# A change to a kernel

A Trainium2 kernel in Tile. Each change is traced through the code before it is run; then its result is given, and at the end why.

## The inputs

From the reference program:

~~~python
D_MODEL = 2048
BATCH = 1
SEQ = 512
DEPTH = 1
DEC_BATCH = 1
DEC_SEQ = 256
PAST_LEN = 128
SSM_WIDTH = 1024
SSM_GROUP = 16
SSM_GROUPS = SSM_WIDTH // SSM_GROUP
SSM_STATE = 64
ATT_HEADS = 4
ATT_HEAD_DIM = 128
ATT_V_DIM = 2 * ATT_HEAD_DIM
ATT_QK_WIDTH = ATT_HEADS * 2 * ATT_HEAD_DIM
ATT_WIDTH = ATT_HEADS * ATT_V_DIM
Q_BLOCK = 128
NUM_BUCKETS = 32
MAX_DISTANCE = 128
PLE_DIM = 256
IN_WIDTH = 2 * SSM_WIDTH + 2 * ATT_QK_WIDTH + 2 * ATT_WIDTH + 2 * D_MODEL
EPS = 1e-6
kernel_name = "hybrid_s5_diffattn_encoder"
_first_inputs = setup_inputs
_narrow_inputs = setup_inputs
~~~

The reference program's inputs, by name, type and shape:

~~~text
x_prompt: float32 [1, 512, 2048]
x_sample: float32 [1, 256, 2048]
p_prompt: float32 [1, 1, 512, 256]
p_sample: float32 [1, 1, 256, 256]
rel_bias: float32 [32, 4]
norm_g: float32 [1, 2048]
w_in: float32 [1, 2048, 10240]
ssm_lambda_re: float32 [1, 2, 64, 64]
ssm_lambda_im: float32 [1, 2, 64, 64]
ssm_log_dt: float32 [1, 2, 64]
ssm_b_re: float32 [1, 2, 64, 64, 16]
ssm_b_im: float32 [1, 2, 64, 64, 16]
ssm_c_re: float32 [1, 2, 64, 16, 64]
ssm_c_im: float32 [1, 2, 64, 16, 64]
ssm_d: float32 [1, 1024]
glu_w: float32 [1, 1024, 1024]
glu_b: float32 [1, 1024]
lam_q1: float32 [1, 128]
lam_k1: float32 [1, 128]
lam_q2: float32 [1, 128]
lam_k2: float32 [1, 128]
subln_g: float32 [1, 256]
w_branch_s: float32 [1, 1024, 2048]
w_branch_a: float32 [1, 1024, 2048]
w_out: float32 [1, 2048, 2048]
ple_norm_g: float32 [1, 2048]
ple_gate_w: float32 [1, 2048, 2048]
ple_proj_w: float32 [1, 256, 2048]
final_g: float32 [2048]
~~~

## The kernel

This version passes the check below. Parts that the changes do not touch are left out, as marked.

~~~python
from collections import deque
from contextlib import ExitStack
import numpy as np
import concourse.bass as bass
from concourse import mybir
F32 = mybir.dt.float32
F32R = mybir.dt.float32r
I32 = mybir.dt.int32
AF = mybir.ActivationFunctionType
ALU = mybir.AluOpType
T = 768
NT = 6
HT = 384
D = 2048
EPS = 1e-6
G = 64
LA = 4
SEQS = ((0, 64), (64, 32))
class Lane:
    def __init__(self):
        self.q = deque()
    def add(self, gen):
        self.q.append(gen)
    def adv(self, part):
        while self.q:
            try:
                next(self.q[0])
                return
            except StopIteration:
                self.q.popleft()
                if part == "P":
                    return
def build(tc, d, dbg=None):
    nc = tc.nc
    es = ExitStack()
    with es:
        es.enter_context(tc.manual_schedule())
        _build(tc, nc, d, es, dbg)
def _build(tc, nc, d, es, dbg):
    SB = dict(reuse_waits="tile")
    cp = es.enter_context(tc.tile_pool(name="const", bufs=1, side="right"))
    wp = es.enter_context(tc.tile_pool(name="wst", bufs=3, side="right"))
    ar = es.enter_context(tc.tile_pool(name="arena", bufs=1, side="right"))
    stp = es.enter_context(tc.tile_pool(name="stage", bufs=3, side="right"))
    sm = es.enter_context(tc.tile_pool(name="small", bufs=4, side="right"))
    ps = es.enter_context(tc.tile_pool(name="ps", bufs=1, space=bass.MemoryType.PSUM))
    dr = es.enter_context(tc.tile_pool(name="dr", bufs=1, space=bass.MemoryType.DRAM))
    def act(out, in_, func=AF.Copy, **kw):
        return nc.scalar.activation(out=out, in_=in_, func=func, **kw)
    def tt(out, a, b, op):
        return nc.vector.tensor_tensor(out=out, in0=a, in1=b, op=op)
    def ts(out, a, s1, s2=None, op0=ALU.mult, op1=None):
        if op1 is None:
            return nc.vector.tensor_scalar(out=out, in0=a, scalar1=s1, scalar2=None, op0=op0)
        return nc.vector.tensor_scalar(out=out, in0=a, scalar1=s1, scalar2=s2, op0=op0, op1=op1)
    def stt(out, a, s, b, op0, op1):
        return nc.vector.scalar_tensor_tensor(out=out, in0=a, scalar=s, in1=b, op0=op0, op1=op1)
    def mm(out, lhsT, rhs, start, stop, **kw):
        return nc.tensor.matmul(out, lhsT, rhs, start=start, stop=stop, **kw)
    def bank(i, name):
        return ps.tile([128, 512], F32, tag=f"b{i}", name=name)
    def dma(out, in_):
        return nc.sync.dma_start(out=out, in_=in_)
    M, A_, S_ = ALU.mult, ALU.add, ALU.subtract
    def split(h, l, x):
        act(h, x)
        tt(l, x, h.bitcast(F32), S_)
    lanes = []
    slot = [0]
    pend = []
    def later(fn, n=1):
        pend.append((slot[0] + n, fn))
    def slot_e():
        slot[0] += 1
        due = [f for s, f in pend if s <= slot[0]]
        pend[:] = [(s, f) for s, f in pend if s > slot[0]]
        for f in due:
            f()
        for ln in lanes:
            ln.adv("E")
    def slot_p():
        for ln in lanes:
            ln.adv("P")
    def flush():
        for _, f in pend:
            f()
        pend.clear()
    def cload(name, shape, eng=None):
        t = cp.tile(list(shape), F32, name="c_" + name)
        nc.scalar.dma_start(out=t, in_=d[name])
        return t
# ... lines 92 to 99 left out
    mhalf = cp.tile([128, NT], F32, name="mhalf")
    nc.vector.memset(mhalf, -0.5)
    def rsqrt_mean(out, ss, n):
        m = sm.tile(list(ss.shape), F32, tag="rsm", name="rsm")
        ts(m, ss, 1.0 / n, EPS, M, A_)
        nc.gpsimd.tensor_tensor(out=out, in0=m, in1=mhalf[:, :ss.shape[1]], op=ALU.pow)
    def dram(name, shape):
        return dr.tile(list(shape), F32, name="d_" + name)
    dsx = dram("sx", (1024, T))
    dsz = dram("sz", (1024, T))
# ... lines 110 to 112 left out
    dyr = dram("yr", (1024, T))
    dy = dram("y", (1024, T))
    dysz = dram("ysz", (1024, T))
# ... lines 116 to 121 left out
    def next_banks(n):
        r = [(rot[0] + i) % rot[1] for i in range(n)]
        rot[0] = (rot[0] + n) % rot[1]
        return r
    pieces = []
    raws, halves = {}, {}
    def wload(j):
        if j < len(pieces):
            blk, pi = pieces[j]
            r = wp.tile([128, 1024], F32, tag="raw", name=f"raw{j}")
            dma(r, blk.pieces[pi])
            raws[j] = r
    def wsplit(j):
        if j < len(pieces):
            r = raws.pop(j)
            h = wp.tile([128, 1024], F32R, tag="wh", name=f"wh{j}")
            l = wp.tile([128, 1024], F32R, tag="wl", name=f"wl{j}")
            split(h, l, r)
            halves[j] = (h, l)
    HALVES = ((0, HT), (HT, T))
    def diag(items, *stages):
        for i in range(len(items) + len(stages) - 1):
            for k, f in enumerate(stages):
                if 0 <= i - k < len(items):
                    f(*items[i - k])
    class Feat:
        def __init__(self, wname, blk, K, xs, evac, rngs=HALVES, pre=None, post=None):
            n = K // 8
            self.pieces = [d[wname][blk * n + i] for i in range(n)]
            self.K, self.xs, self.evac, self.rngs = K, xs, evac, rngs
            self.pre, self.post, self.wait = pre, post, 0
        def begin(self):
            self.acc = [bank(b, "acc")[:, :r[1] - r[0]] for b, r in zip(next_banks(len(self.rngs)), self.rngs)]
        def mms(self, pi, sub, wh, wl):
            xh, xl = self.xs
            for kk in range(4 * sub, 4 * sub + 4):
                k = pi * 8 + kk
                w = slice(kk * 128, kk * 128 + 128)
                for i, (ww, xx) in enumerate(((wl, xh), (wh, xl), (wh, xh))):
                    for acc, (lo, hi) in zip(self.acc, self.rngs):
                        mm(acc, ww[:, w], xx[k][:, lo:hi], start=(k == 0 and i == 0),
                           stop=(k == self.K - 1 and i == 2))
        def end(self):
            self.evac([(slice(*r), a) for a, r in zip(self.acc, self.rngs)])
    class Proj:
        def __init__(self, wname, i, xs, evac):
            self.pieces = [d[wname][i]]
            self.i, self.xs, self.evac = i, xs, evac
            self.pre = self.post = None
            self.wait = 0
        def begin(self):
            pass
        def mms(self, pi, sub, wh, wl):
            xh, xl = self.xs
            for b in (2 * sub, 2 * sub + 1):
                acc = [bank(i, "acc") for i in next_banks(2)]
                for k in range(2):
                    w = slice((2 * b + k) * 128, (2 * b + k + 1) * 128)
                    for i, (ww, xx) in enumerate(((wl, xh), (wh, xl), (wh, xh))):
                        for a, (lo, hi) in zip(acc, HALVES):
                            mm(a[:, :HT], ww[:, w], xx[k][:, lo:hi], start=(k == 0 and i == 0),
                               stop=(k == 1 and i == 2))
                self.evac(4 * self.i + b, acc)
        def end(self):
            pass
    class Tok:
        def __init__(self, wname, first, xs, evac):
            self.pieces = [d[wname][first + i] for i in range(4)]
            self.xs, self.evac = xs, evac
            self.pre = self.post = None
            self.wait = 0
        def begin(self):
            bks = [bank(b, "acc") for b in next_banks(3)]
            self.acc = [bks[i // 2][:, i % 2 * 256:i % 2 * 256 + 256] for i in range(NT)]
        def mms(self, pi, sub, wh, wl):
            xh, xl = self.xs
            for kk in (2 * sub, 2 * sub + 1):
                k = pi * 4 + kk
                w = slice(kk * 256, kk * 256 + 256)
                for t in range(NT):
                    tk = slice(t * 128, (t + 1) * 128)
                    for i, (xx, ww) in enumerate(((xh, wl), (xl, wh), (xh, wh))):
                        mm(self.acc[t], xx[k][:, tk], ww[:, w], start=(k == 0 and i == 0 and t % 2 == 0),
                           stop=(k == 15 and i == 2), skip_group_check=True)
        def end(self):
            self.evac(list(enumerate(self.acc)))
    def slot_tile(tag, dt=F32R):
        return ar.tile([128, T], dt, tag=tag, name=tag)
    blocks = []
    stage = {}
    def stg():
        return stp.tile([128, T], F32, tag="s", name="stg")
    R = cp.tile([128, T], F32, name="R")
    ones = cp.tile([128, 128], F32, name="ones")
    nc.vector.memset(ones, 1.0)
    def token_scale(acc, rs, pes_tag):
        yield
# ... lines 219 to 222 left out
        rsqrt_mean(rs, sp[:, 0:2 * NT].rearrange("p (t x) -> p t x", x=2)[:, :, 0], D)
        rb = stg()
        for t in range(NT):
            ts(rb[:, t * 128:(t + 1) * 128], ones, rs[:, t:t + 1])
        yield
        rp = [bank(4, "rps"), bank(5, "rps")]
        for t in range(NT):
            nc.tensor.transpose(rp[t // 3][:, t % 3 * 128:t % 3 * 128 + 128], rb[:, t * 128:(t + 1) * 128], ident)
        yield
        act(R[:, :HT], rp[0][:, :HT])
        nc.vector.tensor_copy(out=R[:, HT:], in_=rp[1][:, :HT])
        yield
        yield
    hh = [slot_tile(f"a{k}") for k in range(16)]
    hl = [slot_tile(f"a{16 + k}") for k in range(16)]
    rs_x = cp.tile([128, NT], F32, name="rs_x")
    ax_es = ExitStack()
    ax = ax_es.enter_context(tc.tile_pool(name="ax", bufs=1, side="left", **SB))
    praw = [ax.tile([128, T], F32, name=f"praw{k}") for k in range(2)]
    ph = [ax.tile([128, T], F32R, name=f"ph{k}") for k in range(2)]
    pl = [ax.tile([128, T], F32R, name=f"pl{k}") for k in range(2)]
    xraw = {}
    def x_load(i):
        if i < 8:
            xraw[i] = ax.tile([128, 2, T], F32, tag="xr", name="xr", bufs=4)
            dma(xraw[i], d["xT"][:, 2 * i:2 * i + 2])
    def x_gen():
        sqs = []
        accs = [ax.tile([128, T], F32, name=f"sqa{i}") for i in range(2)]
        def add(k, sq):
            e = nc.vector if k % 2 else nc.gpsimd
            a = accs[k % 2]
            if k < 2:
                e.tensor_copy(out=a, in_=sq)
            else:
                e.tensor_tensor(out=a, in0=a, in1=sq, op=A_)
        for s in range(10):
            if s < 8:
                for i in range(2):
                    k = 2 * s + i
                    x = xraw[s][:, i]
                    act(hh[k], x, AF.Copy, scale=norm_g[:, k:k + 1])
                    stt(hl[k], x, norm_g[:, k:k + 1], hh[k].bitcast(F32), M, S_)
            if s > 0:
                for k, sq in sqs:
                    add(k, sq)
                sqs = []
            if 0 < s < 9:
                for i in range(2):
                    k = 2 * s - 2 + i
                    sq = ax.tile([128, T], F32, tag="sq", name="sq", bufs=3)
                    act(sq, xraw[s - 1][:, i], AF.Square)
                    sqs.append((k, sq))
                x_load(s + 3)
# ... lines 277 to 281 left out
    def ev_pp(b, acc):
        s = ax.tile([128, T], F32, tag="pps", name="pps", bufs=4)
        act(s[:, :HT], acc[0][:, :HT])
        nc.vector.tensor_copy(out=s[:, HT:], in_=acc[1][:, :HT])
        later(lambda: dma(dpp[b * 128:(b + 1) * 128, :], s))
    for i in range(4):
        blocks.append(Proj("ple_p", i, (ph, pl), ev_pp))
    end_p = len(blocks)
    def ev_sx(b):
        def f(it):
            st = stg()
            o = st.rearrange("p (s k) -> p k s", s=8)
            v = lambda a: a.rearrange("p (k s) -> p k s", s=8)
            diag(it, lambda r, acc: tt(o[:, r.start // 8:r.stop // 8], v(acc), v(R[:, r]), M))
            later(lambda: dma(dsx[b * 128:(b + 1) * 128, :], st))
        return f
    def ev_silu(dst, b):
        def f(it):
            st = stg()
            diag(it, lambda r, acc: tt(st[:, r], acc, R[:, r], M),
                 lambda r, acc: act(acc, st[:, r], AF.Sigmoid),
                 lambda r, acc: tt(st[:, r], st[:, r], acc, M))
            later(lambda: dma(dst[b * 128:(b + 1) * 128, :], st))
        return f
    def ev_gate(dst, b, raw=False):
        def f(it):
            st = stg()
            fs = [lambda r, acc: tt(st[:, r], acc, R[:, r], M)]
            if not raw:
                fs.append(lambda r, acc: act(st[:, r], st[:, r], AF.Sigmoid))
            diag(it, *fs)
            later(lambda: dma(dst[b * 128:(b + 1) * 128, :], st))
        return f
    SX, SZ, Q_, K_, AZ, GS, GA = 0, 8, 16, 24, 32, 40, 56
    RAW = 4
    hx = (hh, hl)
    for b in range(8):
        blocks.append(Feat("w_in", SX + b, 16, hx, ev_sx(b),
                           post=(lambda: later(lambda: done.add("sx"), 2)) if b == 7 else None))
    blocks[-8].wait = 2
    for b in range(8):
        blocks.append(Feat("w_in", SZ + b, 16, hx, ev_silu(dsz, b),
                           post=(lambda: later(lambda: done.add("sz"), 2)) if b == 7 else None))
    for b in range(8):
        blocks.append(Feat("w_in", AZ + b, 16, hx, ev_silu(daz, b)))
    for b in range(16):
        blocks.append(Feat("w_in", GS + b, 16, hx, ev_gate(dgs, b)))
    for b in range(16 - RAW):
        blocks.append(Feat("w_in", GA + b, 16, hx, ev_gate(dga, b)))
    end_b1 = len(blocks)
    s5c = {}
    def s5_params(sp):
        pes = ExitStack()
        pp = pes.enter_context(tc.tile_pool(name="prep", bufs=1, side="left", **SB))
        F = [128, G]
        def t_(name, shape=F, dt=F32):
            return pp.tile(list(shape), dt, name="p_" + name)
        lre, lim, ldt = t_("lre"), t_("lim"), t_("ldt")
        for t, n in ((ldt, "ldt"), (lre, "lre"), (lim, "lim")):
            dma(t, d[n])
        oh = t_("oh", (32, 1024))
        dma(oh, d["onehot"])
        rb = t_("rb", (32, 4, 128))
        dma(rb, d["relb"])
        yield
        yield
        def dve_exp(out, x):
            xc, n, r, p, m = (t_(k + out.tensor.name) for k in ("xc", "en", "er", "ep", "em"))
            ts(xc, x, -87.0, 88.0, ALU.max, ALU.min)
            ts(n, xc, 1.4426950408889634, 12582912.0, M, A_)
            ts(n, n, -12582912.0, None, A_)
            stt(r, n, -0.693359375, xc, M, A_)
            stt(r, n, 2.12194440e-4, r, M, A_)
            cs = [1.9875691500e-4, 1.3981999507e-3, 8.3334519073e-3, 4.1665795894e-2,
                  1.6666665459e-1, 5.0000001201e-1]
            ts(p, r, cs[0], cs[1], M, A_)
            for c in cs[2:]:
                tt(p, p, r, M)
                ts(p, p, c, None, A_)
            tt(p, p, r, M)
            tt(p, p, r, M)
            tt(p, p, r, A_)
            ts(p, p, 1.0, None, A_)
            ts(n, n, 12582912.0 + 127.0, None, A_)
            e = t_("ee" + out.tensor.name, F, I32)
            nc.vector.tensor_scalar(out=e, in0=n.bitcast(I32), scalar1=23, scalar2=None, op0=ALU.logical_shift_left)
            tt(out, p, e.bitcast(F32), M)
            ts(m, x, -87.0, None, ALU.is_ge)
            tt(out, out, m, M)
        dt, mag, th, tmp = t_("dt"), t_("mag"), t_("th"), t_("tmp")
# ... lines 372 to 379 left out
        n, r, rh, sn, hs = t_("n"), t_("r"), t_("rh"), t_("sn"), t_("hs")
        ts(n, th, 0.15915494309189535, 12582912.0, M, A_)
        ts(n, n, -12582912.0, None, A_)
        rest = 2 * np.pi
        src = th
        for i in range(4):
            if i < 3:
                e = np.floor(np.log2(rest)) - 7
                c = float(np.floor(rest / 2.0 ** e) * 2.0 ** e)
            else:
                c = float(np.float32(rest))
            rest -= c
            stt(r, n, -c, src, M, A_)
            src = r
        PI = 3.1415925
        ts(r, r, -PI, PI, ALU.max, ALU.min)
        ts(rh, r, 0.5)
        act(sn, r, AF.Sin)
        act(hs, rh, AF.Sin)
        pw = t_("pw", (128, 9, 2, G))
        nc.vector.memset(pw[:, 0, 0], 1.0)
        nc.vector.memset(pw[:, 0, 1], 0.0)
        yield
        yield
        cs = t_("cs")
        tt(cs, hs, hs, M)
        ts(cs, cs, -2.0, 1.0, M, A_)
        tt(pw[:, 1, 0], mag, cs, M)
        tt(pw[:, 1, 1], mag, sn, M)
        ar_, ai_ = pw[:, 1, 0], pw[:, 1, 1]
        den, d2, nr, kr, ki = t_("den"), t_("d2"), t_("nr"), sp.tile(F, F32, name="kr"), sp.tile(F, F32, name="ki")
        tt(den, lre, lre, M)
        tt(d2, lim, lim, M)
        tt(den, den, d2, A_)
        nc.vector.reciprocal(out=den, in_=den)
        ts(nr, ar_, -1.0, None, A_)
        u1, u2 = t_("u1"), t_("u2")
        tt(u1, nr, lre, M)
# ... lines 418 to 437 left out
        a8r = sp.tile([128, 2, G], F32, name="a8r")
        a8i = sp.tile([128, 2, G], F32, name="a8i")
        for x in range(2):
            nc.vector.tensor_copy(out=a8r[:, x], in_=pw[:, 8, 0])
        ts(a8i[:, 0], pw[:, 8, 1], -1.0)
        nc.vector.tensor_copy(out=a8i[:, 1], in_=pw[:, 8, 1])
        tw = sp.tile([128, 2, G, 8], F32, name="tw")
        tq = sp.tile([128, 2, G, 8], F32, name="tq")
        f, b = slice(0, 64), slice(64, 128)
        for x in range(2):
            v = pw[:, :, x, :].rearrange("p t g -> p g t")
# ... lines 449 to 455 left out
        for h in range(4):
            bb = [bank(4, "bb"), bank(5, "bb")] if h % 2 == 0 else [bank(6, "bb"), bank(7, "bb")]
            yield
            for i in range(2):
                mm(bb[i], rb[:, h], oh[:, i * 512:(i + 1) * 512], True, True)
            yield
            o = pp.tile([128, 1024], F32, tag="bo", name="bo", bufs=2)
            for i in range(2):
                act(o[:, i * 512:(i + 1) * 512], bb[i])
            later(lambda h=h, o=o: dma(dbias[h], o))
        yield
        yield
# ... lines 468 to 470 left out
    def s5_half(hf, sp):
        tw, tq, kr, ki = (s5c[k] for k in ("tw", "tq", "kr", "ki"))
        GB = 32 * hf
        St = sp.tile([128, 96, 2, 32], F32, tag="st", name="st")
        U = sp.tile([128, 32, 96], F32, tag="u", name="u")
        dsx_v = dsx.rearrange("(g c) (s k) -> s c g k", c=16, s=8)
        for s in range(8):
            dma(U[16 * s:16 * s + 16], dsx_v[s][:, GB:GB + 32, :])
        nc.vector.memset(St[:, 0], 0.0)
        nc.vector.memset(St[:, 64], 0.0)
        ies = ExitStack()
        ip = ies.enter_context(tc.tile_pool(name="s5in", bufs=1, side="left", **SB))
        bds = []
        for i in range(2):
            bd = ip.tile([128, 2, 4, 32], F32, name=f"bd{i}")
            nc.vector.memset(bd, 0.0)
            bds.append(bd)
        bcs = {}
        def load_bc(b):
            if b < 8:
                bcs[b] = ip.tile([128, 4, 4, 16], F32, tag="bc", name="bc", bufs=2)
                dma(bcs[b], d["bc"][:, GB + 4 * b:GB + 4 * b + 4])
# ... lines 493 to 499 left out
        def flat(a):
            return a.rearrange("p g s c -> p g (s c)")
        def tmp2():
            return (ip.tile([128, 4, 8, 16], F32, tag="t1", name="t1"),
                    ip.tile([128, 4, 8, 16], F32, tag="t2", name="t2"))
# ... lines 505 to 524 left out
        def bbar(b):
            g = slice(GB + 4 * b, GB + 4 * b + 4)
            KR = kr[:, g].unsqueeze(2).to_broadcast(R4)
            KI = ki[:, g].unsqueeze(2).to_broadcast(R4)
            bc = bcs[b]
            BR, BI = bc[:, :, 0], bc[:, :, 1]
            bb = ip.tile([128, 2, 4, 16], F32, tag="bb", name="bb", bufs=2)
            u1 = ip.tile(R4, F32, tag="u1", name="u1")
            u2 = ip.tile(R4, F32, tag="u2", name="u2")
# ... lines 534 to 536 left out
            u1 = ip.tile(R4, F32, tag="u1", name="u1")
            u2 = ip.tile(R4, F32, tag="u2", name="u2")
# ... lines 539 to 545 left out
        def put_states(vps, b):
            gs = slice(4 * b, 4 * b + 4)
            for c0, n in SEQS:
                for x in range(2):
                    v = vps[x][:, :HT].rearrange("p (g k) -> p k g", g=4)
                    act(St[0:64, c0 + 1:c0 + n, x, gs], v[0:64, c0:c0 + n - 1])
                    hi, lo = c0 + n - 1, c0
                    act(St[64:128, c0 + 1:c0 + n, x, gs], v[64:128, hi:lo:-1])
        NB = 8
# ... lines 555 to 557 left out
        for b in range(NB + 1):
            if b > 0:
                wt = ip.tile([128, 2, 4, 128], F32, tag="wt", name="wt")
# ... lines 561 to 563 left out
                cprod(b - 1, ctx["c"], tq, q, 1, True)
                later(lambda q=q, b=b: dma(dq[hf * 8 + b - 1], q.rearrange("p x g s -> p (x g s)")))
                load_bc(b + 1)
            yield
# ... lines 568 to 575 left out
            if b < NB:
                w = ip.tile([128, 2, 4, 128], F32, tag="w", name="w")
                bb = ctx.pop(("bb", b))
                cprod(b, (bb[:, 0], bb[:, 1]), tw, w, 0, False)
            yield
# ... lines 581 to 587 left out
            if b > 0:
                if (b - 1) % 2 == 0:
                    ctx["kf"] = ip.tile([128, 2, 8, 16], F32, tag="kf", name="kf")
# ... lines 591 to 596 left out
            yield
            zp = None
            if b > 0 and b % 2 == 0:
                zp = bank(7, "zp")
# ... lines 601 to 604 left out
            if zp is not None:
                g8 = 4 * hf + b // 2 - 1
                z = ip.tile([128, 15, 16], F32, tag="z", name="z", bufs=2)
# ... lines 608 to 612 left out
                stt(z[:, 7], mask16, ssm_d[:, g8:g8 + 1], z[:, 7], M, A_)
                later(lambda z=z, g8=g8: dma(dz[g8 * 128:(g8 + 1) * 128, :], z.rearrange("p l c -> p (l c)")))
            if b + 1 < NB:
                bbar(b + 1)
# ... lines 617 to 624 left out
            if b < NB:
                q = ctx["q"] = ip.tile([128, 2, 4, 128], F32, tag="q", name="q", bufs=2)
                bc = bcs.pop(b)
                ctx["c"] = (bc[:, :, 2], bc[:, :, 3])
                cprod(b, ctx["c"], tq, q, 0, False)
# ... lines 630 to 633 left out
        op = oes.enter_context(tc.tile_pool(name="s5out", bufs=2, side="left", **SB))
        dz_v = dz.rearrange("(g c) z -> c g z", c=16)
        tps, qs = {}, {}
        def load_q(b):
            if b < NB:
                qs[b] = op.tile([128, 2, 4, 128], F32, tag="q", name="q")
                dma(qs[b].rearrange("p x g s -> p (x g s)"), dq[hf * 8 + b])
        def load_t(i):
            if i < 4:
                tps[i] = op.tile([128, 8, 128], F32, tag="tp", name="tp")
                g = slice(GB + 8 * i, GB + 8 * i + 8)
                for s in range(8):
                    dma(tps[i][16 * s:16 * s + 16], dz_v[:, g, (7 - s) * 16:(7 - s) * 16 + 128])
        a8r = s5c["a8r"][:, :, GB:GB + 32]
        a8i = s5c["a8i"][:, :, GB:GB + 32]
        for m in range(1, 64):
            if m < 32:
# ... lines 651 to 653 left out
                t1 = op.tile(sh, F32, tag="s1", name="s1")
                t2 = op.tile(sh, F32, tag="s2", name="s2")
# ... lines 656 to 661 left out
            else:
                prev, cur = St[:, m - 1], St[:, m]
                sh = [128, 2, 32]
                t1 = op.tile(sh, F32, tag="s1", name="s1")
                t2 = op.tile(sh, F32, tag="s2", name="s2")
# ... lines 667 to 670 left out
            if m % 3 == 0:
# ... lines 672 to 678 left out
                yield
        dyr_v = dyr.rearrange("(g c) (t k) -> t c g k", c=16, t=8)
        prevy = None
        for b in range(NB + 1):
            if prevy is not None:
                pb, yps = prevy
                if pb % 2 == 0:
                    Y = op.tile([128, 8, 96], F32, tag="y", name="y")
                act(Y[:, pb % 2 * 4:pb % 2 * 4 + 4].rearrange("p g k -> p (g k)"), yps[:, :HT])
                if pb % 2 == 1:
                    def st(Y=Y, g0=GB + 4 * pb - 4):
                        for t in range(8):
                            dma(dyr_v[t][:, g0:g0 + 8, :], Y[16 * t:16 * t + 16])
                    later(st)
            if b < NB:
                sb = op.tile([128, 4, 2, 96], F32, tag="sb", name="sb")
                gs = slice(4 * b, 4 * b + 4)
                for c0, n in SEQS:
                    for x in range(2):
                        v = St[:, c0:c0 + n, x, gs].rearrange("p k g -> p g k")
                        act(sb[0:64, :, x, c0:c0 + n], v[0:64])
                        nc.vector.tensor_copy(out=sb[64:128, :, x, c0:c0 + n], in_=v[64:128, :, ::-1])
                if b % 2 == 0:
                    load_t(b // 2 + 1)
            yield
            if b < NB:
                yps = bank(6 + b % 2, "yps")
                tp, q = tps[b // 2], qs.pop(b)
                for g in range(4):
                    o = yps[:, g * 96:(g + 1) * 96]
                    mm(o, tp[:, b % 2 * 4 + g], U[:, 4 * b + g], True, False)
                    mm(o, q[:, 0, g], sb[:, g, 0], False, False)
                    mm(o, q[:, 1, g], sb[:, g, 1], False, True)
                prevy = (b, yps)
                load_q(b + 2)
            yield
        yield
        yield
        oes.close()
    done = set()
    def s5_all():
        ses = ExitStack()
        sp = ses.enter_context(tc.tile_pool(name="s5", bufs=1, side="left", **SB))
        yield from s5_params(sp)
        while "sx" not in done:
            yield
            yield
        yield from s5_half(0, sp)
        yield from s5_half(1, sp)
        ses.close()
        yield
        yield
        while "sz" not in done:
            yield
            yield
        ges = ExitStack()
        gp = ges.enter_context(tc.tile_pool(name="gelu", bufs=2, side="left", **SB))
        for b in range(8):
            r = slice(b * 128, (b + 1) * 128)
            y = gp.tile([128, T], F32, tag="y", name="y")
            z = gp.tile([128, T], F32, tag="z", name="z")
            dma(y, dyr[r, :])
            dma(z, dsz[r, :])
            yield
            yield
            p = gp.tile([128, T], F32, tag="p", name="p")
            act(p, y, AF.Square)
            ts(p, p, 0.044715, 1.0, M, A_)
            tt(p, p, y, M)
            yield
            yield
            act(p, p, AF.Sigmoid, scale=1.5957691216057308)
            yn = gp.tile([128, T], F32, tag="yn", name="yn")
            v = lambda a: a.rearrange("p (t k) -> p k t", t=8)
            tt(yn.rearrange("p (k t) -> p k t", t=8), v(y), v(p), M)
            tt(z, z, yn, M)
            def st(r=r, yn=yn, z=z):
                dma(dy[r, :], yn)
                dma(dysz[r, :], z)
            later(st)
            yield
            yield
        yield
        yield
        yield
        yield
        ges.close()
    att = {}
    att_es = ExitStack()
    def open_att():
        att["p"] = att_es.enter_context(tc.tile_pool(name="att", bufs=1, side="left", **SB))
    def atile(tag, shape=(128, T), dt=F32R, bufs=1):
        return att["p"].tile(list(shape), dt, tag=tag, name=tag, bufs=bufs)
    def ev_v(h):
        def f(it):
            vh, vl = att["v", h] = (atile("vh", (128, NT, 256), bufs=2), atile("vl", (128, NT, 256), bufs=2))
            diag(it, lambda t, acc: act(vh[:, t], acc, AF.Copy, scale=rs_x[:, t:t + 1]),
                 lambda t, acc: stt(vl[:, t], acc, rs_x[:, t:t + 1], vh[:, t].bitcast(F32), M, S_))
        return f
    def ev_qk(h, c, n, s):
        def f(it):
            xh, xl = att[n, h, c] = (atile(f"{n}h{c}"), atile(f"{n}l{c}"))
            st = stg()
            diag(it, lambda r, acc: (stt(st[:, r], acc, s, R[:, r], M, M) if n == "q"
                                     else tt(st[:, r], acc, R[:, r], M)),
                 lambda r, acc: act(xh[:, r], st[:, r]),
                 lambda r, acc: tt(xl[:, r], st[:, r], xh[:, r].bitcast(F32), S_))
        return f
    for h in range(4):
        blocks.append(Tok("w_v", 4 * h, hx, ev_v(h)))
        for c in range(2):
            blocks.append(Feat("w_in", K_ + 2 * h + c, 16, hx, ev_qk(h, c, "k", 1.0)))
        for c in range(2):
            blocks.append(Feat("w_in", Q_ + 2 * h + c, 16, hx, ev_qk(h, c, "q", 128.0 ** -0.5),
                               post=(lambda h=h: lane.add(attention(h))) if c == 1 else None))
    for b in range(16 - RAW, 16):
        blocks.append(Feat("w_in", GA + b, 16, hx, ev_gate(dga, b, raw=True)))
    end_b2 = len(blocks)
    lamv = cload("lamv", (128, 4))
    nlam = cp.tile([128, 1], F32, name="nlam")
    subg8 = cp.tile([128, 2], F32, name="subg8")
    def lam_gen():
        pr = sm.tile([128, 2], F32, tag="lam", name="lampr")
        tt(pr, lamv[:, 0:2], lamv[:, 2:4], M)
        ts(subg8, subg, 0.8)
        yield
        lp = bank(7, "lamps")
        mm(lp[:, 0:2], ones, pr, True, True)
        yield
        e = sm.tile([128, 2], F32, tag="lam", name="lame")
        act(e, lp[:, 0:2], AF.Exp)
        tt(nlam, e[:, 1:2], e[:, 0:1], S_)
        ts(nlam, nlam, -(0.8 - 0.6), None, A_)
        yield
        yield
    def attention(h):
# ... lines 815 to 821 left out
        S, P_, SU, W, O, N_ = {}, {}, {}, {}, {}, {}
        def geo(u):
            return (0, 4, 384 - 128 * u) if u < 4 else (512, 2, 384 - 128 * (u - 4))
        def scores(u):
            ko, nk, bo = geo(u)
            n = nk * 128
            S[u] = [bank(4, "s0"), bank(5, "s1")]
            qs = slice(u * 128, (u + 1) * 128)
            for c in range(2):
                (qh, ql), (kh, kl) = qq[c], kk[c]
                ks = slice(ko, ko + n)
                mm(S[u][c][:, :n], qh[:, qs], kl[:, ks], True, False)
                mm(S[u][c][:, :n], ql[:, qs], kh[:, ks], False, False)
                mm(S[u][c][:, :n], qh[:, qs], kh[:, ks], False, True)
        def soft1(u):
            ko, nk, bo = geo(u)
            n = nk * 128
            p = atile("p", (128, 2, 512), F32, bufs=2)
            mx = sm.tile([128, 2], F32, tag="mx", name="mx")
            su = sm.tile([128, 2], F32, tag="su", name="su")
            for c in range(2):
                nc.vector.tensor_tensor_reduce(
                    out=p[:, c, :n], in0=S[u][c][:, :n], in1=tb[:, bo:bo + n], scale=1.0, scalar=-3.0e38,
                    op0=ALU.add, op1=ALU.max, accum_out=mx[:, c:c + 1])
            ts(mx, mx, -1.0)
            for c in range(2):
                act(p[:, c, :n], p[:, c, :n], AF.Exp, bias=mx[:, c:c + 1], accum_out=su[:, c:c + 1])
            P_[u], SU[u] = p, su
        def soft2(u):
            n = geo(u)[1] * 128
            p, su = P_[u], SU[u]
            r = sm.tile([128, 2], F32, tag="r", name="r")
            s1 = sm.tile([128, 1], F32, tag="s1", name="s1")
            nc.vector.reciprocal(out=r, in_=su)
            stt(s1, r[:, 1:2], nlam, su[:, 0:1], M, M)
            stt(p[:, 0, :n], p[:, 1, :n], s1, p[:, 0, :n], M, A_)
            SU[u] = r
        def wt_pe(u):
            nk = geo(u)[1]
            W[u] = bank(6, "wt")
            for i in range(nk):
                nc.tensor.transpose(W[u][:, i * 128:(i + 1) * 128], P_[u][:, 0, i * 128:(i + 1) * 128], ident)
        def wt_split(u):
            n = geo(u)[1] * 128
            wh, wl = atile("wth", (128, 512)), atile("wtl", (128, 512))
            split(wh[:, :n], wl[:, :n], W[u][:, :n])
            W[u] = (wh, wl)
        def pv(u):
            ko, nk, _ = geo(u)
            O[u] = bank(7, "o")
            wh, wl = W[u]
            for i in range(nk):
                w = slice(i * 128, (i + 1) * 128)
                t = ko // 128 + i
                mm(O[u][:, :256], wh[:, w], vl[:, t], i == 0, False)
                mm(O[u][:, :256], wl[:, w], vh[:, t], False, False)
                mm(O[u][:, :256], wh[:, w], vh[:, t], False, i == nk - 1)
        def onorm(u):
            o, r = O[u][:, :256], SU[u]
            on = atile("on", (128, 256), F32, bufs=2)
            ss = sm.tile([128, 1], F32, tag="oss", name="oss")
            rs = sm.tile([128, 1], F32, tag="ors", name="ors")
            act(on, o, AF.Square, scale=r[:, 0:1], accum_out=ss)
            rsqrt_mean(rs, ss, 256)
            tt(rs, rs, r[:, 0:1], M)
            act(on, o, AF.Copy, scale=rs)
            N_[u] = on
        def ot_pe(u):
            O[u] = bank(7, "ot")
            for e in range(2):
                nc.tensor.transpose(O[u][:, e * 128:(e + 1) * 128], N_[u][:, e * 128:(e + 1) * 128], ident)
        def ot_out(u):
            ot = atile("ot", (128, 2, 128), F32, bufs=2)
            for e in range(2):
                act(ot[:, e], O[u][:, e * 128:(e + 1) * 128], AF.Copy, scale=subg8[:, e:e + 1])
            dst = do[h * 256:(h + 1) * 256, u * 128:(u + 1) * 128].rearrange("(e p) t -> p e t", p=128)
            later(lambda: dma(dst, ot))
        yield
        scores(0)
# ... lines 901 to 928 left out
    def y_prep():
        raw = {}
        def ld(ks):
            for k in ks:
                raw[k] = stg()
                dma(raw[k], dy[k * 128:(k + 1) * 128, :])
        def sp(ks):
            for k in ks:
                yh[k], yl[k] = slot_tile(f"a{k}"), slot_tile(f"a{16 + k}")
                split(yh[k], yl[k], raw.pop(k))
        yield
        yield
# ... lines 941 to 954 left out
    def ld_stage(key, src):
        def f():
            stage[key] = stg()
            dma(stage[key], src)
        return f
    def ev_glu(b):
        def f(it):
            st, z = stg(), stage.pop(("ysz", b))
            y2h[b], y2l[b] = slot_tile(f"a{8 + b}"), slot_tile(f"a{24 + b}")
            diag(it, lambda r, acc: act(st[:, r], acc, AF.Sigmoid, bias=glu_b[:, b:b + 1]),
                 lambda r, acc: tt(st[:, r], st[:, r], z[:, r], M),
                 lambda r, acc: act(y2h[b][:, r], st[:, r]),
                 lambda r, acc: tt(y2l[b][:, r], st[:, r], y2h[b][:, r].bitcast(F32), S_))
        return f
    for b in range(8):
        blocks.append(Feat("glu_w", b, 8, (yh, yl), ev_glu(b),
                           pre=ld_stage(("ysz", b), dysz[b * 128:(b + 1) * 128, :])))
    end_c = len(blocks)
    oh_, ol_, tsb, mh, ml, gas = {}, {}, {}, {}, {}, {}
    ypool = {}
    y_es, ef_es = ExitStack(), ExitStack()
    def ytile(i, dt=F32R):
        return ypool["p"].tile([128, T], dt, tag=f"y{i}", name=f"y{i}")
# ... lines 978 to 991 left out
    TS = [f"a{i}" for i in range(8)] + [f"a{i}" for i in range(16, 24)]
    def ev_ds(b):
        def f(it):
            tsb[b] = slot_tile(TS[b], F32)
            g = stage.pop(("gs", b))
            diag(it, lambda r, acc: tt(tsb[b][:, r], acc, g[:, r], M))
        return f
    def m_tile(b):
        if b < 8:
            return slot_tile(f"a{8 + b}"), slot_tile(f"a{24 + b}")
        if b < 12:
            return ytile(16 + b - 8), ytile(20 + b - 8)
        return slot_tile(TS[b - 12]), slot_tile(TS[b - 8])
    def ev_da(b):
        def f(it):
            mh[b], ml[b] = m_tile(b)
            g = stage.pop(("ga", b))
            if b >= 16 - RAW:
                act(g, g, AF.Sigmoid)
            diag(it, lambda r, acc: tt(g[:, r], acc, g[:, r], M),
                 lambda r, acc: tt(g[:, r], g[:, r], tsb[b][:, r], A_),
                 lambda r, acc: act(mh[b][:, r], g[:, r]),
                 lambda r, acc: tt(ml[b][:, r], g[:, r], mh[b][:, r].bitcast(F32), S_))
        return f
# ... lines 1016 to 1024 left out
    rs_h = cp.tile([128, NT], F32, name="rs_h")
    rs_o = cp.tile([128, NT], F32, name="rs_o")
    def sum_squares(name, b, r, sq):
        if b == 0:
            nc.vector.tensor_copy(out=ef[name][:, r], in_=sq[:, r])
        else:
            tt(ef[name][:, r], ef[name][:, r], sq[:, r], A_)
    def hn_split(k):
        if k < 4:
            nh[k], nl[k] = slot_tile(TS[8 + k]), slot_tile(TS[12 + k])
        else:
            nh[k], nl[k] = m_tile(k - 4)
        act(nh[k], ht[k], AF.Copy, scale=ple_g[:, k:k + 1])
        stt(nl[k], ht[k], ple_g[:, k:k + 1], nh[k].bitcast(F32), M, S_)
    def ev_e(b):
        def f(it):
            h = ht[b] = ytile(b, F32)
            x = stage.pop(("x", b))
            diag(it, lambda r, acc: tt(h[:, r], acc, x[:, r], A_),
                 lambda r, acc: act(x[:, r], h[:, r], AF.Square),
                 lambda r, acc: sum_squares("sqh", b, r, x))
            if b < 4:
                later(lambda: hn_split(b), 2)
        return f
    for b in range(16):
        blocks.append(Feat("w_out", b, 16, (mh, ml), ev_e(b), pre=ld_stage(("x", b), d["xT"][:, b])))
    end_e = len(blocks)
    def hn_gen():
        for ks in ((4, 5, 6, 7), (8, 9, 10, 11), (12, 13), (14, 15)):
            for k in ks:
                hn_split(k)
            if ks[0] == 14:
                lane.add(token_scale(ef["sqh"], rs_h, "h"))
            yield
            yield
    PRO, SAM = ((0, 512),), ((512, T),)
    def ev_f(b, last=False):
        def f(it):
            h, p, st = ht[b], stage.pop(("pp", b)), stg()
            diag(it, lambda r, acc: tt(st[:, r], acc, R[:, r], M),
                 lambda r, acc: act(st[:, r], st[:, r], AF.Sigmoid),
                 lambda r, acc: tt(st[:, r], st[:, r], p[:, r], M),
                 lambda r, acc: tt(h[:, r], h[:, r], st[:, r], A_),
                 lambda r, acc: act(p[:, r], h[:, r], AF.Square),
                 lambda r, acc: sum_squares("sqo", b, r, p),
                 lambda r, acc: act(h[:, r], h[:, r], AF.Copy, scale=final_g[:, b:b + 1]))
        return f
    def f_block(b, rngs, post=None):
        lo, hi = rngs[0][0], rngs[-1][1]
        def pre():
            t = stage["pp", b] = stg()
            dma(t[:, lo:hi], dpp[b * 128:(b + 1) * 128, lo:hi])
        return Feat("ple_g_w", b, 16, (nh, nl), ev_f(b), rngs=rngs, pre=pre, post=post)
    def out_prompt():
        yield
        sp = bank(6, "ssps")
        for t in range(4):
            mm(sp[:, 2 * t:2 * t + 2], ef["sqo"][:, t * 128:(t + 1) * 128], ones[:, 0:2], True, True)
        yield
        rsqrt_mean(rs_o[:, 0:4], sp[:, 0:8].rearrange("p (t x) -> p t x", x=2)[:, :, 0], D)
        rb = slot_tile(TS[9 - 8], F32)[:, :512]
        for t in range(4):
            ts(rb[:, t * 128:(t + 1) * 128], ones, rs_o[:, t:t + 1])
        yield
        rp = bank(4, "rps")
        for t in range(4):
            nc.tensor.transpose(rp[:, t * 128:t * 128 + 128], rb[:, t * 128:(t + 1) * 128], ident)
        yield
        act(rb, rp)
        for b in range(16):
            h = ht[b][:, 0:512]
            (nc.gpsimd if b % 3 == 2 else nc.vector).tensor_tensor(out=h, in0=h, in1=rb, op=M)
            later(lambda b=b, h=h: dma(d["ypT"][b * 128:(b + 1) * 128, :], h))
            if b % 2 == 1:
                yield
                yield
    for b in range(12):
        blocks.append(f_block(b, HALVES))
    for b in range(12, 16):
        blocks.append(f_block(b, PRO, post=(lambda: lane.add(out_prompt())) if b == 15 else None))
    for b in range(12, 16):
        blocks.append(f_block(b, SAM))
    def out_sample():
        tps = {}
        def tr(t, i, bs, bk=None):
            if (t, i) not in tps:
                tps[t, i] = bank(bk, "otp")
            for b in bs:
                nc.tensor.transpose(tps[t, i][:, b % 4 * 128:b % 4 * 128 + 128],
                                    ht[b][:, 512 + t * 128:640 + t * 128], ident)
        free = [4, 5, 6, 7] + next_banks(4)
        order = [(0, 0), (0, 1), (0, 2), (1, 0), (1, 1), (1, 2), (0, 3), (1, 3)]
        for (t, i), bk in zip(order[:6], free):
            tr(t, i, range(4 * i, 4 * i + 4), bk)
        tr(0, 3, range(12, 15), free[6])
        sp = bank(free[7], "ssps")
        for t in range(2):
            o = 512 + t * 128
            mm(sp[:, 2 * t:2 * t + 2], ef["sqo"][:, o:o + 128], ones[:, 0:2], True, True)
        rsqrt_mean(rs_o[:, 4:6], sp[:, 0:4].rearrange("p (t x) -> p t x", x=2)[:, :, 0], D)
        tr(0, 3, (15,))
        for n, (t, i) in enumerate(order):
            if n == 1:
                tr(1, 3, range(12, 16), free[0])
            o = slot_tile(TS[n], F32)[:, :512]
            if n % 2:
                ts(o, tps[t, i], rs_o[:, 4 + t:5 + t])
            else:
                act(o, tps[t, i], AF.Copy, scale=rs_o[:, 4 + t:5 + t])
            (nc.scalar if n % 2 else nc.sync).dma_start(
                out=d["ys"][t * 128:(t + 1) * 128, i * 512:(i + 1) * 512], in_=o)
    def run_blocks(lo, hi):
        for j in range(start_of[lo], start_of[hi]):
            blk, pi = pieces[j]
            if pi == 0:
                if blk.pre:
                    blk.pre()
                blk.begin()
            for f in hooks.pop(j, ()):
                f()
            wload(j + LA)
            wsplit(j + 2)
            wh, wl = halves.pop(j)
            for sub in range(2):
                slot_e()
                blk.mms(pi, sub, wh, wl)
                slot_p()
            if pi == len(blk.pieces) - 1:
                if blk.wait:
                    later(blk.end, blk.wait)
                else:
                    blk.end()
                if blk.post:
                    blk.post()
    hooks = {}
    start_of = []
# ... lines 1161 to 1164 left out
    def drain():
        while lane.q or lane2.q:
            slot_e()
            slot_p()
# ... lines 1169 to 1182 left out
    wsplit(1)
    lane.add(x_gen())
    lane.add(s5_all())
    run_blocks(0, end_b1)
    drain()
    open_att()
    lane.add(lam_gen())
    hooks[start_of[end_b2] - 2] = [lambda: lane2.add(y_prep())]
    run_blocks(end_b1, end_b2)
    drain()
    att_es.close()
    flush()
    ypool["p"] = y_es.enter_context(tc.tile_pool(name="y", bufs=1, side="left", **SB))
    lane.add(o_prep())
    run_blocks(end_b2, end_d)
    drain()
    efp = ef_es.enter_context(tc.tile_pool(name="ef", bufs=1, side="left", **SB))
    ef["sqh"] = efp.tile([128, T], F32, name="sqh")
    hooks[start_of[end_e] - 1] = [lambda: lane2.add(hn_gen())]
    run_blocks(end_d, end_e)
    ef["sqo"] = slot_tile(TS[0], F32)
# ... lines 1204 to 1207 left out
    out_sample()
    for n, t in (("sx", dsx), ("sz", dsz), ("az", daz), ("gs", dgs), ("ga", dga), ("y", dy), ("ysz", dysz),
                 ("bias", dbias), ("o", do)):
        if dbg and n in dbg:
# ... lines 1212 to 1214 left out
def _bucket(rel):
    n = abs(rel)
    b = n if n < 8 else 8 + sum(n >= c for c in (12, 16, 23, 32, 46, 64, 91))
    return b + (16 if rel > 0 else 0)
def layout(i):
    c = np.ascontiguousarray
    i = {k: np.asarray(v) for k, v in i.items()}
    def feat(w):
        K, N = w.shape
        return c(w.reshape(K // 1024, 8, 128, N // 128, 128).transpose(3, 0, 2, 1, 4).reshape(-1, 128, 1024))
    def tok(w, n):
        K, N = w.shape
        kp = 1024 // n
        return c(w.reshape(K // (128 * kp), kp, 128, N // n, n).transpose(3, 0, 2, 1, 4).reshape(-1, 128, 1024))
    def col(v):
        return c(v.reshape(-1, 128).T)
# ... lines 1231 to 1237 left out
    return {
        "xT": c(np.concatenate([i["x_prompt"][0], i["x_sample"][0]], 0).T.reshape(16, 128, T).transpose(1, 0, 2)),
        "ident": np.eye(128, dtype=np.float32),
        "mask16": np.tile(np.eye(16, dtype=np.float32), (8, 1)),
        "onehot": onehot,
        "relb": c(np.repeat(i["rel_bias"][:, :, None], 128, 2)),
        "norm_g": col(i["norm_g"][0]),
        "w_in": feat(np.concatenate([w_in[:, :4096], w_in[:, 5120:]], 1)),
        "w_v": tok(w_in[:, 4096:5120], 256),
        "lre": dirn(i["ssm_lambda_re"]),
        "lim": dirn(i["ssm_lambda_im"]),
        "ldt": c(np.repeat(i["ssm_log_dt"][0][:, None, :], 64, 1).reshape(128, 64)),
        "bc": c(bc.reshape(128, 64, 4, 16)),
        "ssm_d": col(i["ssm_d"][0]),
# ... lines 1252 to 1264 left out
OUTS = {"ypT": (D, 512), "ys": (256, D)}
def outputs(r):
    return np.ascontiguousarray(r["ypT"].T).reshape(1, 512, D), r["ys"].reshape(1, 256, D)
def kernel(**inputs):
# ... lines 1269 to 1273 left out
    d = {k[3:]: nc.dram_tensor(k, a.shape, mybir.dt.from_np(a.dtype), kind="ExternalInput").ap()
         for k, a in arrays.items()}
    for n, shape in OUTS.items():
        d[n] = nc.dram_tensor("out_" + n, shape, F32, kind="ExternalOutput").ap()
# ... lines 1278 to 1282 left out
~~~

## The check

Each version is built for the chip and then run in the instruction-level simulator with its race detector on. The run must end, and the outputs must be finite and agree with the reference within bounds. A version can fail by a data race, a semaphore race, a deadlock, NaN or inf, wrong values, a read of memory that it has not written, or a refusal by the build. The simulator fills memory that was never written with NaN and refuses most reads of bytes that still belong to an earlier tile. Tile gives a tile its slot at its first write; tiles of one tag take their slots in the order in which the code first writes them, while other ready work may be reordered; a deadlock over slots is found when the kernel is built.

## Change 1, to the kernel above

~~~diff
--- before.py
+++ after.py
@@ -317,7 +317,7 @@
     hx = (hh, hl)
     for b in range(8):
         blocks.append(Feat("w_in", SX + b, 16, hx, ev_sx(b),
-                           post=(lambda: later(lambda: done.add("sx"), 2)) if b == 7 else None))
+                           post=(lambda b=b: later(lambda: done.add(f"sx{b // 4}"), 2)) if b % 4 == 3 else None))
     blocks[-8].wait = 2
     for b in range(8):
         blocks.append(Feat("w_in", SZ + b, 16, hx, ev_silu(dsz, b),
@@ -720,10 +720,13 @@
         ses = ExitStack()
         sp = ses.enter_context(tc.tile_pool(name="s5", bufs=1, side="left", **SB))
         yield from s5_params(sp)
-        while "sx" not in done:
+        while "sx0" not in done:
             yield
             yield
         yield from s5_half(0, sp)
+        while "sx1" not in done:
+            yield
+            yield
         yield from s5_half(1, sp)
         ses.close()
         yield
@@ -732,30 +735,37 @@
             yield
             yield
         ges = ExitStack()
-        gp = ges.enter_context(tc.tile_pool(name="gelu", bufs=2, side="left", **SB))
-        for b in range(8):
-            r = slice(b * 128, (b + 1) * 128)
-            y = gp.tile([128, T], F32, tag="y", name="y")
-            z = gp.tile([128, T], F32, tag="z", name="z")
-            dma(y, dyr[r, :])
-            dma(z, dsz[r, :])
-            yield
-            yield
-            p = gp.tile([128, T], F32, tag="p", name="p")
-            act(p, y, AF.Square)
-            ts(p, p, 0.044715, 1.0, M, A_)
-            tt(p, p, y, M)
-            yield
-            yield
-            act(p, p, AF.Sigmoid, scale=1.5957691216057308)
-            yn = gp.tile([128, T], F32, tag="yn", name="yn")
-            v = lambda a: a.rearrange("p (t k) -> p k t", t=8)
-            tt(yn.rearrange("p (k t) -> p k t", t=8), v(y), v(p), M)
-            tt(z, z, yn, M)
-            def st(r=r, yn=yn, z=z):
-                dma(dy[r, :], yn)
-                dma(dysz[r, :], z)
-            later(st)
+        gp = ges.enter_context(tc.tile_pool(name="gelu", bufs=3, side="left", **SB))
+        yz, ps_ = {}, {}
+        def g_load(b):
+            if b < 8:
+                yz[b] = gp.tile([128, T], F32, tag="y", name="y"), gp.tile([128, T], F32, tag="z", name="z")
+                dma(yz[b][0], dyr[b * 128:(b + 1) * 128, :])
+                dma(yz[b][1], dsz[b * 128:(b + 1) * 128, :])
+        g_load(0)
+        yield
+        yield
+        for b in range(9):
+            if b < 8:
+                y = yz[b][0]
+                p = ps_[b] = gp.tile([128, T], F32, tag="p", name="p")
+                act(p, y, AF.Square)
+                ts(p, p, 0.044715, 1.0, M, A_)
+                tt(p, p, y, M)
+                act(p, p, AF.Sigmoid, scale=1.5957691216057308)
+            if b > 0:
+                r = slice(b * 128 - 128, b * 128)
+                y, z = yz.pop(b - 1)
+                p = ps_.pop(b - 1)
+                yn = gp.tile([128, T], F32, tag="yn", name="yn")
+                v = lambda a: a.rearrange("p (t k) -> p k t", t=8)
+                tt(yn.rearrange("p (k t) -> p k t", t=8), v(y), v(p), M)
+                tt(z, z, yn, M)
+                def st(r=r, yn=yn, z=z):
+                    dma(dy[r, :], yn)
+                    dma(dysz[r, :], z)
+                later(st)
+            g_load(b + 1)
             yield
             yield
         yield
@@ -1077,6 +1087,8 @@
         return Feat("ple_g_w", b, 16, (nh, nl), ev_f(b), rngs=rngs, pre=pre, post=post)
     def out_prompt():
         yield
+        yield
+        yield
         sp = bank(6, "ssps")
         for t in range(4):
             mm(sp[:, 2 * t:2 * t + 2], ef["sqo"][:, t * 128:(t + 1) * 128], ones[:, 0:2], True, True)
@@ -1093,7 +1105,7 @@
         act(rb, rp)
         for b in range(16):
             h = ht[b][:, 0:512]
-            (nc.gpsimd if b % 3 == 2 else nc.vector).tensor_tensor(out=h, in0=h, in1=rb, op=M)
+            (nc.gpsimd if b % 2 else nc.vector).tensor_tensor(out=h, in0=h, in1=rb, op=M)
             later(lambda b=b, h=h: dma(d["ypT"][b * 128:(b + 1) * 128, :], h))
             if b % 2 == 1:
                 yield
~~~

### Trace

1. The diff, hunk by hunk.
 - `post` of the SX blocks: `done` gets `sx0` after block 3 and `sx1` after block 7, in place of one `sx`.
 - `s5_all`: half 0 waits for `sx0`, half 1 for `sx1`. This touches DRAM tile `dsx` and SBUF tile `U`.
 - Gelu loop: pool bufs go from 2 to 3, with tags y, z, p, yn. Loads run one trip ahead and the second stage one trip behind. It touches `dyr`, `dsz`, `dy` and `dysz`.
 - `out_prompt`: two more yields before the sum in bank 6.
 - `out_prompt`: odd `b` multiplies on GpSimd, where `b % 3 == 2` did before.

2. First, is `dsx` complete for half 0 when `sx0` appears? `dsx.rearrange("(g c) (s k) -> s c g k", c=16, s=8)` sliced `[GB:GB + 32]` with GB=0 covers rows 0 to 511. `ev_sx(b)` stores rows `b*128:(b+1)*128`, so blocks 0 to 3 supply exactly those rows. For half 1, GB=32 gives rows 512 to 1023, from blocks 4 to 7. Split and data agree.

3. Is the store traced before the flag? For block 3, `wait` is 0, so `blk.end()` runs `ev_sx`, which calls `later(dma)` with n=1; `blk.post()` then calls `later(..., 2)`. With slot counter s, the store is issued at s+1 and the flag set at s+2. `slot_e` runs due functions before it advances the lanes. Block 0 has `wait = 2`, but each block has 2 pieces of 2 subs, 4 slots, so its end falls inside block 1 and its store long before block 3 ends. The U loads therefore follow all four stores in trace order, and the tracked DRAM dependency supplies the wait.

4. Which `b` does the flag lambda see? `lambda b=b:` binds it when the block is made, and the inner lambda reads that binding: b=3 gives `sx0`, b=7 gives `sx1`. The printed lines hold no other user of the name `sx` in `done`; the `("sx", dsx)` pair belongs to debug output.

5. Half 0 now overlaps blocks 4 to 7. Do their stores collide with the U loads? Stores write rows 512 and up; loads read rows 0 to 511. The bytes are disjoint. Any extra wait from coarse tracking would point from a later instruction to an earlier one, so it makes no cycle.

6. Lane parity: the generator expects E then P. The new loop before half 1 yields twice per trip or not at all, and `s5_half` ends after paired yields. Matmuls in half 1 stay in P. The banks in the S5 code are 4 to 7; the feature accumulators come from `next_banks`, whose limit `rot[1]` is set in left-out lines. If they shared a bank, Tile would make the later tile wait for the earlier one's release, or the build would find a deadlock.

7. The gelu pool: 4 tags x 3 bufs x 768 x 4 bytes = 36,864 bytes per partition. It opens after `ses.close()`. On the same left side, the s5 pool held St (96x2x32x4 = 24,576) and U (32x96x4 = 12,288), already 36,864, plus tw and tq at 4,096 each (2x64x8x4) and the inner pools. The new pool stays under that earlier footprint, as far as the printed pools show.

8. Gelu trips by hand. `g_load(0)` fills y0, z0.
 - b=0: p0 computed from y0; `g_load(1)` takes slot 1.
 - b=1: p1 from y1; then y0, z0, p0 are popped, yn0 written, z0 multiplied in place, stores queued; `g_load(2)` takes slot 2.
 - b=2: at the start of the next `slot_e` the stores of yn0 and z0 are issued, before the lane advances. Then p2, yn1, z1, and `g_load(3)` takes slot 0.
 
 Is z0 still waiting for its store when slot 0 is taken? No: the store was issued earlier in that same `slot_e`, so the load waits on a store that precedes it on the queue's trace. y0 and p0 had their last read at b=1; yn has three slots and one new tile per trip.
 - b=8: only the second stage runs, for block 7; `g_load(9)` does nothing.

9. Who writes the bytes read? `y` at trip b was loaded in trip b-1 and the Square read waits on that DMA. `p` is written by Square, scaled, multiplied, then passed through Sigmoid with scale 1.5957691216057308 one trip before `v(p)` reads it. The formula is unchanged. `r = slice(b*128-128, b*128)` matches block b-1, and `st` binds r, yn, z as defaults. All of `yn` is written, since `(k t)` covers 96x8.

10. The first `dyr` load: the last `Y` store of half 1 is queued at b=NB, followed by two pairs of yields inside `s5_half` and another after `ses.close()`. It is issued before `g_load(0)`. `dsz` is covered by the `sz` loop, still in place ahead of the pool.

11. Closing `ges`: the last `later(st)` is followed by two yields in the loop and four after it, so the stores are traced before `ges.close()`. `y_prep` comes after a drain.

12. `out_prompt` delay. It was E yield, P matmul; it is now E, P, E yields, then P matmul, so parity holds. Is `sqo` complete? `post` of block 15 PRO follows its `end()`, so all of `sqo[:, :512]` is written. SAM blocks write columns 512 and up.

13. Does the generator still finish before `out_sample` reuses TS[1], its `rb` slot? Four SAM blocks x 2 pieces x 2 subs = 16 E slots. The generator needs 2 for the opening yields, 1 for rsqrt and 8 for the pairs, 11 in all; the last stores come one slot later. Lines near the end are left out, but 16 slots suffice without them.

14. GpSimd multiplies: `h` and `rb` are fp32 SBUF tiles, `rb` having been copied out of bank 4 by `act(rb, rp)`. The Trainium skill forbids GpSimd only PSUM operands here; its sharing of ports with VectorE blocks rather than corrupts. Each b owns a different `ht[b]`, and each store waits on its own multiply. Each Q7 core works on its own partitions, and no multiply reads another multiply's output.

15. Weighing: nothing found fails. The riskiest new access is the reload of z's slot two trips after its in-place product; it is closed by `later(st)` being run at the top of `slot_e` before the lane reaches `g_load(b + 1)`. The early read of `dsx` is closed by the row split in step 2 and the n=1 and n=2 delays. The forecast is that the version passes.

Verdict before the run: it passes the check (chance of passing: 90 in 100).

### Result

The version passed the check.

## Why change 1 passed

A near version deadlocked:

~~~text
DeadlockException: Deadlock detected!
Tile z_8858 (needed by I-8860, InstDMACopy from kernel.py::63) is waiting for a slot of tag 'z' (without tag= or offset=, a tile's tag is its name) of pool 'gelu' (bufs=2); all of that tag's slots are held by z_8783, z_8816.
If the tiles on a line above must be live at the same time, raise bufs= for their tag or give some of them another tag.
  line 1288, in kernel: with tile.TileContext(nc) as tc:
~~~

From that version to this one:

~~~diff
--- before.py
+++ after.py
@@ -736,5 +736,5 @@
             yield
         ges = ExitStack()
-        gp = ges.enter_context(tc.tile_pool(name="gelu", bufs=2, side="left", **SB))
+        gp = ges.enter_context(tc.tile_pool(name="gelu", bufs=3, side="left", **SB))
         yz, ps_ = {}, {}
         def g_load(b):
@@ -1088,4 +1088,6 @@
     def out_prompt():
         yield
+        yield
+        yield
         sp = bank(6, "ssps")
         for t in range(4):
@@ -1104,5 +1106,5 @@
         for b in range(16):
             h = ht[b][:, 0:512]
-            (nc.gpsimd if b % 3 == 2 else nc.vector).tensor_tensor(out=h, in0=h, in1=rb, op=M)
+            (nc.gpsimd if b % 2 else nc.vector).tensor_tensor(out=h, in0=h, in1=rb, op=M)
             later(lambda b=b, h=h: dma(d["ypT"][b * 128:(b + 1) * 128, :], h))
             if b % 2 == 1:
~~~

The place most likely to break was `g_load(b + 1)` at the end of each gelu trip. In trip b the product `tt(z, z, yn, M)` fills block b-1's z, and its DRAM store is only queued by `later(st)`. That store is emitted at the top of the next `slot_e`, so the load after it in the same trip comes ahead of it in program order.

With `bufs=2`, the load of z2 at the end of trip 1 needs the slot of z0. Its store is not yet emitted, and both go through `nc.sync`. The message shows this: `z_8858`, needed by an `InstDMACopy`, waits on pool `gelu`, tag `z`, both slots held. That the two holders are z0 and z1 is likely, since only instance numbers are printed.

With `bufs=3`, z2 takes the free third slot. z3, at the end of trip 2, takes z0's slot, and by then `slot_e` has emitted z0's store before advancing the lanes. The two other differences, in `out_prompt`, do not touch this pool. The rule comes from the message and from the code's order: under `tc.manual_schedule()`, when both go through the same engine, a tile's last reader must be emitted before the load that needs its slot.

The trace in hindsight. Step 8 decided it: it took z0's slot only at `g_load(3)`, after `slot_e` had issued its store. Step 15 misstates the margin: "two trips after its in-place product". z0 is multiplied in trip 1 and its slot is reloaded at the end of trip 2, so it is one trip; three is the smallest count that works. Step 8 did not test that with two slots the same load would stand ahead of the store. Step 6's claim that `s5_half` ends after paired yields partly rests on left-out lines, as does step 7's footprint. The pass shows that the gelu pool fits in this build; it does not show the lane parity, which the check does not judge. Chip behaviour was not run.

To carry over. When a loop is pipelined so that loads run ahead and stores are deferred, count the tiles of each tag whose last reader is not yet emitted when the next load is emitted, and compare that count with `bufs`.
